# A change to a kernel

A Trainium2 kernel in raw Bass for eight cores. Each change is traced through the code before it is run; then its result is given, and at the end why.

## The inputs

From the reference program:

~~~python
D_MODEL = 2048
BATCH = 2
SEQ = 4096
DEPTH = 1
N_MEM = 256
ATT_HEAD_DIM = 128
ATT_WIDTH = D_MODEL // 2
ATT_HEADS = ATT_WIDTH // ATT_HEAD_DIM
MOBA_BLOCK = 256
MOBA_TOPK = 3
Q_CHUNK = 64
SGU_WIDTH = D_MODEL // 2
SGU_CHUNK = 128
SGU_GROUP_DIM = 128
SGU_GROUPS = SGU_WIDTH // SGU_GROUP_DIM
MEM_HEADS = 4
MEM_WIDTH = D_MODEL // 2
MEM_HEAD_DIM = MEM_WIDTH // MEM_HEADS
N_BRANCH = 3
DN_ALPHA = (2 * DEPTH) ** 0.25
DN_BETA = (8 * DEPTH) ** -0.25
LN_EPS = 1e-5
IN_WIDTHS = (ATT_WIDTH, ATT_WIDTH, ATT_WIDTH, ATT_WIDTH,
             SGU_WIDTH, SGU_WIDTH, SGU_WIDTH,
             MEM_WIDTH, MEM_WIDTH,
             N_BRANCH * D_MODEL)
def setup_inputs(seed: int = 0) -> dict:
    key = jax.random.key(seed)
    ks = jax.random.split(key, 32)
    def nrm(k, shape, fan_in, scale=1.0):
        return jax.random.normal(k, shape, jnp.float32) * (scale * fan_in ** -0.5)
    in_scales = (1.0, 1.0, DN_BETA, 1.0, DN_BETA, DN_BETA, 1.0, 1.0, 1.0, 1.0)
    w_in = jnp.concatenate([nrm(ks[10 + i], (D_MODEL, w), D_MODEL, sc)
                            for i, (w, sc) in enumerate(zip(IN_WIDTHS, in_scales))], axis=1)
    return {
        'x': jax.random.normal(ks[0], (BATCH, SEQ, D_MODEL), jnp.float32),
        'mem': jax.random.normal(ks[1], (BATCH, N_MEM, D_MODEL), jnp.float32),
        'w_in': w_in,
        'w_mem_k': nrm(ks[2], (D_MODEL, MEM_WIDTH), D_MODEL),
        'w_mem_v': nrm(ks[3], (D_MODEL, MEM_WIDTH), D_MODEL, DN_BETA),
        'w_s': nrm(ks[4], (SGU_GROUPS, SGU_CHUNK, SGU_CHUNK), SGU_CHUNK),
        'b_s': 1.0 + 0.1 * jax.random.normal(ks[5], (SGU_GROUPS, SGU_CHUNK), jnp.float32),
        'ln_v_g': 1.0 + 0.02 * jax.random.normal(ks[6], (SGU_WIDTH,), jnp.float32),
        'ln_v_b': 0.02 * jax.random.normal(ks[7], (SGU_WIDTH,), jnp.float32),
        'w_branch_attn': nrm(ks[8], (ATT_WIDTH, D_MODEL), ATT_WIDTH, DN_BETA),
        'w_branch_sgu': nrm(ks[9], (SGU_WIDTH, D_MODEL), SGU_WIDTH, DN_BETA),
        'w_branch_mem': nrm(ks[20], (MEM_WIDTH, D_MODEL), MEM_WIDTH, DN_BETA),
        'w_out': nrm(ks[21], (D_MODEL, D_MODEL), D_MODEL, DN_BETA),
        'ln_g': 1.0 + 0.02 * jax.random.normal(ks[22], (D_MODEL,), jnp.float32),
        'ln_b': 0.02 * jax.random.normal(ks[23], (D_MODEL,), jnp.float32),
    }
~~~

## The kernel

This version passes the check below. Parts that the changes do not touch are left out, as marked.

~~~python
import concourse.bass as bass
import concourse.mybir as mybir
import numpy as np
from contextlib import ExitStack
from concourse.bass_utils import run_bass_kernel_spmd
F32 = mybir.dt.float32
BF16 = mybir.dt.bfloat16
AF = mybir.ActivationFunctionType
ALU = mybir.AluOpType
AX = mybir.AxisListType
BIGM = 1.0e4
SCALE_A = 128.0 ** -0.5
# ... lines 13 to 15 left out
KB = 1024
class Sem:
    def __init__(self, handle, name, counts):
        self.handle, self.name, self.n = handle, name, 0
        self.known = counts.get(name)
        self.now = {}
    def up(self, *event, by=1):
        self.n += by
        self.now[event] = self.n
        return by
# ... lines 26 to 30 left out
    def wait_ge(self, sem, *event):
        v = sem.value(event)
        if v > self.past.get(sem.name, 0):
            self.h.wait_ge(sem.handle, v)
            self.past[sem.name] = v
class Banks:
    def __init__(self, known):
        self.known, self.now, self.emptied, self.turn = known, {}, {}, {}
    def take(self, pe, ring, tile, *emptied_by):
        i = self.turn.get(ring, 0)
        self.turn[ring] = i + 1
        bank = ring[i % len(ring)]
        for sem, *event in self.emptied.get(bank, ()):
            pe.wait_ge(sem, *event)
        self.emptied[bank] = emptied_by
        self.now[tile] = bank
        return bank
    def of(self, *tile):
        return self.known[tile] if self.known else 0
def attention_units():
    units = []
    for half in range(2):
# ... lines 53 to 65 left out
UNITS = attention_units()
NU = len(UNITS)
# ... lines 68 to 76 stand in the diff
def build(counts, places):
    nc = bass.Bass("TRN2", target_bir_lowering=False)
    di = lambda name, shape: nc.dram_tensor(name, shape, F32, kind="ExternalInput").ap()
# ... lines 80 to 97 left out
    lng_d = di("lng", [1, 2048])
    lnb_d = di("lnb", [1, 2048])
# ... lines 100 to 109 stand in the diff
        def sem(name):
            s = Sem(st.enter_context(nc.semaphore(name)), name, counts)
            sems.append(s)
            return s
# ... lines 114 to 120 stand in the diff
        trib = sbt("trib", [128, 128], BF16)
        past_s = sbt("past_s", [128, 8, 16], F32)
        pm1 = sbt("pm1", [128, 8, 16], F32)
# ... lines 124 to 131 stand in the diff
        otmp = sbt("otmp", [128, 512], F32)
        bst = sbt("bst", [128, 8, 4, 6], F32)
        mvs = sbt("mvs", [128, 8, 2], F32)
        rstd = sbt("rstd", [128, 8], F32)
        nmr = sbt("nmr", [128, 8], F32)
        PS = [st.enter_context(nc.psum_tensor("ps%d" % i, [128, 512], F32)) for i in range(8)]
        def P(kb, n, dt=BF16):
            o = int(kb * 512)
            return R_P[:, o:o + n] if dt == BF16 else R_P[:, o:o + 2 * n].bitcast(F32)
        xT = R_XT[:, :].rearrange("p (k t) -> p k t", k=16)
# ... lines 142 to 166 stand in the diff
        sm = P(48, 128, F32).rearrange("p (t n) -> p t n", t=8)
        sel = P(48.5, 128, F32).rearrange("p (t n) -> p t n", t=8)
# ... lines 169 to 178 stand in the diff
        szc = [P(8 + 4 * i, 2048).rearrange("p (c t) -> p c t", c=2) for i in range(2)]
        gate = [P(16 + 4 * i, 1024, F32) for i in range(3)]
        wbr_sb = [[P(44 + 6 * p + 2 * br, 1024).rearrange("p (k n) -> p k n", k=8) for br in range(3)] for p in range(2)]
        m0, m1 = rden[:], otmp[:]
        wo_at = [[P(0, 8192), P(28, 8192), P(72, 6144), R_XT[:, 0:8192]][q].rearrange("p (k n) -> p k n", n=512) for q in range(4)]
# ... lines 184 to 188 left out
        l_ident, l_tri, l_trilf, l_wst, l_bs, l_memT = [sem("l_" + n) for n in "ident tri trilf wst bs memT".split()]
        l_past, l_addc, l_lnvg, l_lnvb, l_lng, l_lnb = [sem("l_" + n) for n in "past addc lnvg lnvb lng lnb".split()]
        l_xo = [sem("l_xo%d" % i) for i in range(9)]
        l_vg = [[sem("l_vg%d%d" % (half, i)) for i in range(9 - half)] for half in range(2)]
        l_wk = [sem("l_wk%d" % i) for i in range(8)]
        l_va = [[sem("l_va%d%d" % (i, j)) for j in range(2)] for i in range(2)]
        l_xc = [sem("l_xc%d" % i) for i in range(2)]
        l_ws = [sem("l_ws%d" % i) for i in range(4)]
        l_kt = [sem("l_kt%d" % i) for i in range(2)]
        l_vh = [sem("l_vh%d" % i) for i in range(2)]
# ... lines 199 to 214 stand in the diff
        dve_c, dve_kv, dve_sel, dve_msk, dve_fin, dve_ln, dve_mix, dve_mem, dve_mrg, dve_o, dve_vg = [
            sem("dve_" + n) for n in "c kv sel msk fin ln mix mem mrg o vg".split()]
# ... lines 217 to 227 left out
        for i, (n, c, _) in enumerate(W):
# ... lines 229 to 234 left out
        ALL8, SCORES, SIDE, PAIR = tuple(range(8)), (4, 5, 6, 7), (4, 5, 6, 7, 3), (6, 7)
        def pool_program(h):
# ... lines 237 to 288 left out
            def load_wo(q):
                for j in range(2):
# ... lines 291 to 294 left out
                    elif q == 2:
# ... lines 296 to 298 left out
            for c in range(4):
# ... lines 300 to 306 stand in the diff
            for fc in range(1, 16):
# ... lines 308 to 310 left out
                if fc in (3, 6, 9):
                    e.wait_ge(pe_mem, "pv", 3, 1, 1)
# ... lines 313 to 316 left out
        def sp_program(h):
            e = Engine(h)
            def load_kt(hd):
                h.dma_start(out=kt_sb[hd % 2], in_=kT_d[hd]).then_inc(l_kt[hd % 2].handle, l_kt[hd % 2].up(hd, by=16))
            def load_vh(hd):
                h.dma_start(out=vh_sb[hd % 2], in_=v_d[hd]).then_inc(l_vh[hd % 2].handle, l_vh[hd % 2].up(hd, by=16))
            def load_mask(hd, g):
                if hd >= 1:
                    e.wait_ge(dve_msk, hd - 1, max(i for i, u in enumerate(UNITS) if any(k[0] == g for k, _, _ in u[2])))
                e.wait_ge(st_sel, hd)
                src = sel_d[hd].rearrange("(n t) q -> n (t q)", t=8)[2 * g:2 * g + 2, 128 * g:1024].partition_broadcast(128)
                dst = mask[:, m_off[g]:m_off[g] + 2 * m_w[g]].rearrange("p (a w) -> p a w", a=2)
                h.dma_start(out=dst, in_=src).then_inc(l_mask[g].handle, l_mask[g].up(hd, by=16))
# ... lines 330 to 332 left out
            h.dma_start(out=lnvg_b, in_=lnvg_d.partition_broadcast(128)).then_inc(l_lnvg.handle, l_lnvg.up(by=16))
            h.dma_start(out=lnvb_b, in_=lnvb_d.partition_broadcast(128)).then_inc(l_lnvb.handle, l_lnvb.up(by=16))
# ... lines 335 to 339 left out
                h.dma_start(out=kT_d[hd][:, 0:1024], in_=kso[hd % 4]).then_inc(st_ko[hd % 4].handle, st_ko[hd % 4].up(hd, by=16))
# ... lines 341 to 346 stand in the diff
                e.wait_ge(act_kv, "k", g, 6)
                e.wait_ge(dve_kv, "k", g, 7)
                p0 = 1024 + 384 * g
                h.dma_start(out=kT_d[:, :, p0:p0 + 384].rearrange("h d t -> d h t"), in_=kst[g % 2]).then_inc(st_k[g % 2].handle, st_k[g % 2].up(g, by=16))
# ... lines 351 to 356 stand in the diff
                        s.handle, s.up(g, by=16))
                    if g == 7 and half == 0:
# ... lines 359 to 365 left out
                        h.dma_start(out=bsb, in_=bs_d.partition_broadcast(128)).then_inc(l_bs.handle, l_bs.up(by=16))
                        store_sel(h, e, 0)
                        for m in range(3):
                            load_mask(0, m)
            for half in range(2):
                e.wait_ge(st_vo[half])
# ... lines 372 to 411 stand in the diff
                    for br in range(3):
                        e.wait_ge(pe_br, 15, 1, br)
                h.dma_start(out=rr[tt], in_=xown[tt]).then_inc(l_rr[tt].handle, l_rr[tt].up(tt, by=16))
                if tt == 2:
                    h.dma_start(out=lng_b, in_=lng_d.partition_broadcast(128)).then_inc(l_lng.handle, l_lng.up(by=16))
                    h.dma_start(out=lnb_b, in_=lnb_d.partition_broadcast(128)).then_inc(l_lnb.handle, l_lnb.up(by=16))
            for tt in range(8):
                sl = tt % 6
                for j, cs in enumerate(PIECES[tt]):
                    e.wait_ge(dve_o, "y", tt, j)
                    s = st_out[sl][j]
                    h.dma_start(out=out_d[tt][:, cs], in_=rr[sl][:, cs]).then_inc(s.handle, s.up(tt, by=16))
# ... lines 424 to 430 left out
        def store_sel(h, e, hd):
            e.wait_ge(dve_sel, hd, "selT")
            h.dma_start(out=sel_d[hd], in_=selT).then_inc(st_sel.handle, st_sel.up(hd, by=16))
        def pe_program(h):
# ... lines 435 to 441 left out
            for part, pairs in enumerate(VG_PARTS):
                k0, k1 = 2 * pairs[0], 2 * pairs[-1] + 1
# ... lines 444 to 479 left out
            def proj(ring, name, c, half, ks=range(16)):
                sl = slot_of[name, c]
                if ks[0] == 0:
                    e.wait_ge(l_ws[sl], name, c)
                    if name in ("q", "qc"):
                        who = (act_kv if half == 0 else dve_kv, name, c, half)
                    else:
                        who = (act_proj, name, c, half)
                    bank_of[name] = banks.take(e, ring, (name, c, half), who)
                for kc in ks:
                    i = h.matmul(PS[bank_of[name]][:, :], lhsT=ws[sl][:, kc, :], rhs=xT[:, kc, half * 512:(half + 1) * 512], start=kc == 0, stop=kc == 15)
                if ks[-1] == 15:
                    i.then_inc(pe_proj.handle, pe_proj.up(name, c, half))
# ... lines 493 to 553 left out
            def score(hd, ui):
# ... lines 555 to 557 left out
                for (g, r), x0, x1 in UNITS[ui][2]:
                    k = k_pos(g, r) * 128
                    i = h.matmul(PS[b][:, c:c + x1 - x0], lhsT=kt_sb[hd % 2][:, k:k + 128], rhs=qT[hd % 2][:, x0:x1], start=True, stop=True)
                    c += x1 - x0
                i.then_inc(pe_att.handle, pe_att.up("s", hd, ui))
            def pv(hd, ui):
                half, g, parts = UNITS[ui]
# ... lines 565 to 621 stand in the diff
                    proj(SCORES, "z", nxt, 1)
# ... lines 623 to 631 left out
            def pv_c(hc, half, mt):
# ... lines 633 to 641 left out
                i = h.matmul(PS[2][:, :], lhsT=onesb[:], rhs=p, start=mt == 0, stop=mt == 1)
                i.then_inc(pe_mem.handle, pe_mem.up("pv", hc, half, mt))
# ... lines 644 to 649 stand in the diff
                for half in range(2):
                    for mt in range(2):
                        score_c(hc, half, mt)
                        proj(SIDE, *side[half], mt)
# ... lines 654 to 687 left out
        def act_program(h):
# ... lines 689 to 700 left out
            for hd in range(8):
# ... lines 702 to 704 left out
                h.copy(out=kso[hd % 4][:, 0:512], in_=PS[banks.of("ko", hd, 0)][:, :]).then_inc(act_kv.handle, act_kv.up("ko", hd))
# ... lines 706 to 708 left out
            for half in range(2):
# ... lines 710 to 716 stand in the diff
                    e.wait_ge(pe_att, "s", hd - 2, NU - 1)
                e.wait_ge(pe_proj, "q", hd, 0)
                h.copy(out=qT[hd % 2][:, 0:512], in_=PS[banks.of("q", hd, 0)][:, :]).then_inc(act_kv.handle, act_kv.up("q", hd, 0))
            def gated(name, c, dst, func):
                for half in range(2):
                    e.wait_ge(pe_proj, name, c, half)
                    h.activation(out=dst[:, half * 512:(half + 1) * 512], in_=PS[banks.of(name, c, half)][:, :], func=func).then_inc(
                        act_proj.handle, act_proj.up(name, c, half))
            for g in range(8):
# ... lines 726 to 732 left out
                for hd in range(0, 8, 2):
# ... lines 734 to 736 left out
                    h.copy(out=kst[g % 2][:, hd, :], in_=PS[banks.of("k", g, hd)][:, 0:384]).then_inc(act_kv.handle, act_kv.up("k", g, hd))
                e.wait_ge(dve_c, "wcb")
                e.wait_ge(pe_proj, "mk", g, 1)
                h.copy(out=mkT[:, g, :], in_=PS[banks.of("mk", g)][:, 0:256]).then_inc(act_mem.handle, act_mem.up("mk", g))
# ... lines 741 to 743 left out
                h.copy(out=mvt[g % 2], in_=PS[banks.of("mv", g)][:, 0:256]).then_inc(act_mem.handle, act_mem.up("mv", g))
                for half in range(2):
                    for t in range(3):
                        if KV_ON_ACT(t, half):
# ... lines 748 to 754 stand in the diff
            gated("zg", 0, szg, AF.Silu)
            gated("u", 0, gu, AF.Gelu_apprx_tanh)
            for half in range(2):
                e.wait_ge(st_v[0][half], 6)
            gated("z", 0, sz[0], AF.Silu)
            def qc_in(c):
                hc = c // 2
                if hc >= 2:
                    e.wait_ge(pe_mem, "s", hc - 2, 1, 1)
                elif hc == 0:
                    e.wait_ge(dve_mix, 7, 1, "y")
                e.wait_ge(pe_proj, "qc", c, 0)
                h.copy(out=qc[hc % 2][:, c % 2, 0:512], in_=PS[banks.of("qc", c, 0)][:, :]).then_inc(act_kv.handle, act_kv.up("qc", c, 0))
            for hd in range(8):
                nxt = hd + 1
                for ui, (half, g, parts) in enumerate(UNITS):
# ... lines 771 to 783 stand in the diff
                e.wait_ge(dve_mix, hd, 1, "y")
                gated("zg", nxt, szg, AF.Silu)
                gated("u", nxt, gu, AF.Gelu_apprx_tanh)
                if hd >= 1:
                    e.wait_ge(dve_fin, hd - 1, 1, "y")
# ... lines 789 to 794 left out
            def exp_c(hc, half, mt):
                k = hc * 4 + half * 2 + mt
# ... lines 797 to 803 stand in the diff
            def gate_in(br, fc, half):
                if fc >= 1:
                    e.wait_ge(dve_mrg, fc - 1, half, "m%d" % br)
                e.wait_ge(pe_proj, "g%d" % br, fc, half)
# ... lines 808 to 814 stand in the diff
                c = 2 * hc + 2
# ... lines 816 to 842 left out
                h.activation(out=rstd[:, tt:tt + 1], in_=mvs[:, tt, 1:2], func=AF.Sqrt, bias=LN_EPS, scale=1.0).then_inc(act_ln.handle, act_ln.up("o", tt))
# ... lines 844 to 849 stand in the diff
                        v = gv[:, tt, half * 512:(half + 1) * 512]
# ... lines 851 to 855 left out
                        h.tensor_tensor(out=v, in0=PS[banks.of("vg", part, tt, half)][:, :], in1=v, op=ALU.add).then_inc(dve_vg.handle, dve_vg.up(part, tt, half))
# ... lines 857 to 885 left out
            for hd in range(8):
                for half in range(2):
# ... lines 888 to 895 left out
                    h.reduce_sum(out=kms[:, hd, 16 * half:16 * half + 16:4], in_=ps[:, :].rearrange("p (a b) -> p a b", a=4), axis=AX.X).then_inc(
                        dve_kv.handle, dve_kv.up("kor", hd, half))
                norm_v(hd)
            for half in range(2):
# ... lines 900 to 906 stand in the diff
                    e.wait_ge(pe_att, "s", hd - 2, NU - 1)
                e.wait_ge(pe_proj, "q", hd, 1)
                h.tensor_copy(out=qT[hd % 2][:, 512:1024], in_=PS[banks.of("q", hd, 1)][:, :]).then_inc(dve_kv.handle, dve_kv.up("q", hd, 1))
# ... lines 910 to 913 left out
            def past_scores(hd):
                up = lambda what: dve_sel.up(hd, what)
                e.wait_ge(pe_att, "sb", hd)
# ... lines 917 to 941 left out
            def turned_sel(hd):
                if hd >= 1:
                    e.wait_ge(st_sel, hd - 1)
                e.wait_ge(pe_att, "selT", hd)
                h.tensor_copy(out=selT, in_=PS[banks.of("selT", hd)][:, 0:64].bitcast(BF16)).then_inc(dve_sel.handle, dve_sel.up(hd, "selT"))
            def memory_v(c):
                e.wait_ge(pe_mem, "mvT", c)
                h.tensor_copy(out=mvv[:, :, c * 128:(c + 1) * 128], in_=PS[banks.of("mvT", c)][:, 0:128].bitcast(BF16).rearrange("p (a b) -> p a b", a=2)).then_inc(
                    dve_mem.handle, dve_mem.up("mv", c))
            for g in range(8):
                if g == 7:
                    q_in(0)
                if g < 2:
                    for i in range(4):
# ... lines 956 to 961 stand in the diff
                    if hd % 2 == 1:
# ... lines 963 to 967 left out
                    h.reduce_sum(out=kms[:, hd, 4 * g + 1:4 * g + 4], in_=ps[:, 0:384].rearrange("p (a b) -> p a b", a=3), axis=AX.X).then_inc(
                        dve_kv.handle, dve_kv.up("kr", g, hd))
                if g == 7:
# ... lines 971 to 973 left out
                    h.tensor_scalar(out=kmb[:], in0=kmt[:], scalar1=1.0 / 256.0, scalar2=None, op0=ALU.mult).then_inc(dve_kv.handle, dve_kv.up("kmb"))
                for half in range(2):
                    for t in range(3):
# ... lines 977 to 980 left out
                        if not KV_ON_ACT(t, half):
# ... lines 982 to 988 stand in the diff
            def mixed(g):
                for hb in range(2):
                    cs = slice(hb * 512, (hb + 1) * 512)
                    up = lambda what: dve_mix.up(g, hb, what)
# ... lines 993 to 998 left out
                    h.tensor_tensor(out=mtmp.rearrange("p (a b) -> p a b", a=4), in0=PS[banks.of("mix", g, hb)][:, :].rearrange("p (a b) -> p a b", a=4),
                                    in1=bsb[:, g * 128:(g + 1) * 128].unsqueeze(1).broadcast_to([128, 4, 128]), op=ALU.add).then_inc(dve_mix.handle, up("b"))
# ... lines 1001 to 1009 left out
            def seen(hd, ui):
                half, g, parts = UNITS[ui]
# ... lines 1012 to 1020 left out
                for n, ((kg, r), x0, x1) in enumerate(parts):
# ... lines 1022 to 1025 left out
                    if two:
                        v = p[:, c:c + 2 * w].rearrange("p (a b) -> p a b", a=2)
                        m = mask[:, o:o + w].unsqueeze(1).broadcast_to([128, 2, w])
                    else:
                        v, m = p[:, c:c + w], mask[:, o:o + w]
# ... lines 1031 to 1060 stand in the diff
                    e.wait_ge(pe_mem, "s", hc - 2, 1, 1)
                elif hc == 0:
                    e.wait_ge(dve_mix, 7, 1, "y")
                e.wait_ge(pe_proj, "qc", c, 1)
                h.tensor_copy(out=qc[hc % 2][:, c % 2, 512:1024], in_=PS[banks.of("qc", c, 1)][:, :]).then_inc(dve_kv.handle, dve_kv.up("qc", c, 1))
            for hd in range(8):
# ... lines 1067 to 1099 stand in the diff
                e.wait_ge(pe_mem, "pv", hc, half, 1)
                if half == 1:
                    e.wait_ge(dve_mem, hc, 0, "y1")
                elif hc >= 1:
                    e.wait_ge(dve_mem, hc - 1, 1, "y1")
                else:
                    e.wait_ge(dve_fin, 7, 1, "y")
                h.reciprocal(out=rden[:], in_=PS[2][:, :]).then_inc(dve_mem.handle, up("r"))
                e.wait_ge(dve_mem, hc, half, "r")
                for dc in range(2):
                    if dc == 1:
                        e.wait_ge(dve_mem, hc, half, "y0")
                    h.tensor_tensor(out=otmp[:], in0=PS[dc][:, :], in1=rden[:], op=ALU.mult).then_inc(dve_mem.handle, up("o%d" % dc))
# ... lines 1113 to 1141 left out
            for tt, q in O_ORDER:
                r = rr[tt % 6]
                cs = slice(q * 512, (q + 1) * 512)
# ... lines 1145 to 1166 left out
        with nc.Block() as block:
            @block.sync
            def _(h):
                sp_program(h)
            @block.scalar
            def _(h):
                act_program(h)
            @block.vector
            def _(h):
                dve_program(h)
            @block.gpsimd
            def _(h):
                pool_program(h)
            @block.tensor
            def _(h):
                pe_program(h)
        return nc, {s.name: s.now for s in sems}, banks.now
def build_program():
    _, counts, places = build({}, {})
# ... lines 1186 to 1197 left out
    _CONST.update(ident=np.eye(128, dtype=np.float32), tril=(s <= t).astype(np.float32))
# ... lines 1199 to 1246 left out
def kernel(**inputs):
# ... lines 1248 to 1253 left out
    for c in range(8):
        b, own, _ = _core_rows(c)
# ... lines 1256 to 1259 left out
~~~

## The check

Each version is built for the chip and then run in the instruction-level simulator with its race detector on. The run must end, and the outputs must be finite and agree with the reference within bounds. A version can fail by a data race, a semaphore race, a deadlock, NaN or inf, wrong values, a read of memory that it has not written, or a refusal by the build. The simulator fills memory that was never written with NaN and refuses most reads of bytes that still belong to an earlier tile.

## Change 1, to the kernel above

~~~diff
--- before.py
+++ after.py
@@ -68,9 +68,21 @@
 LAST = {half: max(i for i, u in enumerate(UNITS) if u[0] == half) for half in range(2)}
 FIRST = {half: min(i for i, u in enumerate(UNITS) if u[0] == half) for half in range(2)}
 LAG = 4
-GROUP_ENDS = (11, 23, 39)
-def group_of(ui):
-    return sum(ui > end for end in GROUP_ENDS)
+VW = 132
+def out_place(t):
+    return (2, 129 * (t // 4)) if t % 4 == 3 else (t // 4, 129 * (t % 4))
+def out_steps():
+    first, last = {}, {}
+    for ui, (half, _, parts) in enumerate(UNITS):
+        for n, (_, x0, x1) in enumerate(parts):
+            for t in range(x0 // 128, x1 // 128):
+                first.setdefault((half, out_place(t)[0]), (ui, n, t))
+                last[half, out_place(t)[0]] = (ui, n, t)
+    return set(first.values()), set(last.values())
+OUT_FIRST, OUT_LAST = out_steps()
+SIDE_0 = {ui: 2 if ui % 2 == 0 and ui < 10 else 1 for ui in range(11)}
+SIDE_1 = {ui: 2 if ui % 2 == 1 and ui < 22 else 1 for ui in range(13, 24)}
+SIDE_2 = {ui: 2 if ui < 38 else 1 for ui in range(31, 40)}
 WARM = 48
 def k_pos(g, r):
     return g if r == 0 else 8 + 3 * g + r - 1
@@ -100,10 +112,8 @@
     ident_d = di("ident", [128, 128])
     out_d = nc.dram_tensor("out", [8, 128, 2048], F32, kind="ExternalOutput").ap()
     kT_d = nc.dram_tensor("kT_scr", [8, 128, 4096], BF16).ap()
-    v_d = nc.dram_tensor("v_scr", [8, 128, 32, 128], BF16).ap()
+    v_d = nc.dram_tensor("v_scr", [8, 128, 32, VW], BF16).ap()
     sel_d = nc.dram_tensor("sel_scr", [8, 128, 128], BF16).ap()
-    den_d = nc.dram_tensor("den_scr", [8, 2, 4, 512], F32).ap()
-    rec_d = nc.dram_tensor("rec_scr", [8, 2, 512], F32).ap()
     with ExitStack() as st:
         sbt = lambda name, shape, dt: st.enter_context(nc.sbuf_tensor(name, shape, dt))
         sems = []
@@ -114,7 +124,7 @@
         banks = Banks(places)
         R_XT = sbt("R_XT", [128, 16 * KB], BF16)
         R_Y = sbt("R_Y", [128, 24 * KB], BF16)
-        R_MG = sbt("R_MG", [128, 16 * KB], BF16)
+        R_MG = sbt("R_MG", [128, 8 * KB + 2 * 32 * VW], BF16)
         R_P = sbt("R_P", [128, 42 * KB], BF16)
         identb = sbt("identb", [128, 128], BF16)
         onesb = sbt("onesb", [128, 128], BF16)
@@ -124,8 +134,7 @@
         addc = sbt("addc_s", [128, 8, 16], F32)
         kms = sbt("kms", [128, 8, 32], F32)
         kmt = sbt("kmt", [128, 8, 16], F32)
-        dq = sbt("dq", [32, 2, 4, 16], F32)
-        rq = sbt("rq", [32, 2, 2, 16], F32)
+        rsum = sbt("rsum", [128, 2, 4], F32)
         kmb = sbt("kmb", [128, 8, 16], BF16)
         wcb = sbt("wcb", [128, 8, 128], BF16)
         rden = sbt("rden", [128, 512], F32)
@@ -142,25 +151,26 @@
         Y = R_Y[:, :].rearrange("p (c t) -> p c t", c=24)
         wk_at = lambda hd: R_Y[:, (0 if hd < 4 else 8192) + hd * 2048:(0 if hd < 4 else 8192) + (hd + 1) * 2048].rearrange("p (k n) -> p k n", k=16)
         wk_sb = [wk_at(hd) for hd in range(8)]
-        wB = R_MG[:, :].rearrange("p (h k n) -> p h k n", h=2, k=16)
-        merged = R_MG[:, :].rearrange("p (c t) -> p c t", c=16)
+        wB = R_MG[:, 0:16 * KB].rearrange("p (h k n) -> p h k n", h=2, k=16)
+        merged = R_MG[:, 0:16 * KB].rearrange("p (c t) -> p c t", c=16)
         ws = [P(60 + 4 * i, 2048).rearrange("p (k n) -> p k n", k=16) for i in range(4)]
         gv = P(0, 8192, F32).rearrange("p (t c) -> p t c", t=8)
         lnvg_b, lnvb_b, vn0 = P(60, 1024, F32), P(64, 1024, F32), P(68, 1024, F32)
         wst = P(76, 1024, F32).rearrange("p (g t) -> p g t", g=8)
         trilf = P(80, 128, F32)
         kso = [P(32 + 2 * i, 1024) for i in range(4)]
-        vso = P(40, 8192).rearrange("p (h t d) -> p h t d", h=8, t=8)
+        vso = P(40, 64 * VW).rearrange("p (h t d) -> p h t d", h=8, t=8)
         xc = [P(12 * i, 6144).rearrange("p (k t) -> p k t", k=16) for i in range(2)]
         kst = [P(32 + 6 * i, 3072).rearrange("p (h t) -> p h t", h=8) for i in range(2)]
-        vst = [P(44 + 6 * i, 3072).rearrange("p (h t d) -> p h t d", h=8, t=3) for i in range(2)]
+        vst = [P(44 + 6.1875 * i, 24 * VW).rearrange("p (h t d) -> p h t d", h=8, t=3) for i in range(2)]
         memT = P(24, 4096).rearrange("p (k m) -> p k m", k=16)
         m_w = [1024 - 128 * g for g in range(8)]
         m_off = [2 * sum(m_w[:g]) for g in range(8)]
         mask = P(0, 9216)
         bsb = P(24, 1024, F32)
         mvt = [otmp[:, 128 * i:128 * i + 128].bitcast(BF16) for i in range(2)]
-        pT = [P(kb, 512) for kb in (*range(28, 40), *range(18, 22))]
+        pT = [P(kb, 512) for kb in (*range(28, 40), *range(18, 21))]
+        identf = P(21, 128, F32)
         NP = len(pT)
         gu, szg = P(40, 1024), P(42, 1024)
         sz = [P(44 + 2 * i, 1024) for i in range(2)]
@@ -169,10 +179,10 @@
         top8 = P(49, 64, F32).rearrange("p (t e) -> p t e", t=8)
         selb, selT = P(49.25, 128), P(49.5, 128)
         mtmp = P(50, 512, F32)
-        dsb = [P(52 + 2 * i, 512, F32) for i in range(2)]
-        qT = [P(56 + 2 * i, 1024) for i in range(2)]
+        otok = [P(52 + 2 * i, 512, F32).rearrange("p (t d) -> p t d", t=4) for i in range(2)]
+        qT = [P(58 - 2 * i, 1024) for i in range(2)]
         kt_sb = [R_MG[:, i * 4096:(i + 1) * 4096] for i in range(2)]
-        vh_sb = [R_MG[:, 8192 + i * 4096:8192 + (i + 1) * 4096].rearrange("p (n d) -> p n d", n=32) for i in range(2)]
+        vh_sb = [R_MG[:, 8 * KB + i * 32 * VW:8 * KB + (i + 1) * 32 * VW].rearrange("p (n d) -> p n d", n=32) for i in range(2)]
         mkT = P(76, 2048).rearrange("p (c m) -> p c m", c=8)
         mvv = P(80, 2048).rearrange("p (t c) -> p t c", t=2)
         qc = [P(kb, 2048).rearrange("p (c t) -> p c t", c=2) for kb in (40, 4)]
@@ -199,16 +209,13 @@
         l_mask = [sem("l_mask%d" % g) for g in range(8)]
         l_wbr = [[sem("l_wbr%d%d" % (p, br)) for br in range(3)] for p in range(2)]
         l_wo = [[sem("l_wo%d%d" % (q, j)) for j in range(2)] for q in range(4)]
-        l_den = [sem("l_den%d" % i) for i in range(2)]
-        l_rec = [sem("l_rec%d" % i) for i in range(2)]
+        l_identf = sem("l_identf")
         l_rr = [sem("l_rr%d" % i) for i in range(6)]
         st_ko = [sem("st_ko%d" % i) for i in range(4)]
         st_vo = [sem("st_vo%d" % i) for i in range(2)]
         st_k = [sem("st_k%d" % i) for i in range(2)]
         st_v = [[sem("st_v%d%d" % (i, j)) for j in range(2)] for i in range(2)]
         st_sel = sem("st_sel")
-        st_den = [sem("st_den%d" % i) for i in range(2)]
-        st_rec = [sem("st_rec%d" % i) for i in range(2)]
         st_out = [[sem("st_out%d%d" % (i, j)) for j in range(4 if i == 1 else 2)] for i in range(6)]
         pe_kv, pe_proj, pe_att, pe_mix, pe_mem, pe_br, pe_o = [sem("pe_" + n) for n in "kv proj att mix mem br o".split()]
         act_kv, act_proj, act_exp, act_ln, act_mem, act_vg = [sem("act_" + n) for n in "kv proj exp ln mem vg".split()]
@@ -300,7 +307,7 @@
                 stream(("qc", 2 * c), ("qc", 2 * c + 1), ("zc", 2 * c), ("zc", 2 * c + 1))
                 if c == 1:
                     e.wait_ge(dve_fin, 7, 1, "y")
-                    e.wait_ge(pe_att, "pv", 7, group_of(NU - 1))
+                    e.wait_ge(pe_att, "pv", 7, NU - 1)
                     load_wbr(0)
                     load_wbr(1)
             stream(("g0", 0), ("g1", 0), ("g2", 0))
@@ -341,6 +348,7 @@
             for half in range(2):
                 e.wait_ge(act_kv, "vo", 6 if half == 0 else 7, half)
                 e.wait_ge(dve_kv, "vo", 7 if half == 0 else 6, half)
+                e.wait_ge(dve_c, "vso ones")
                 h.dma_start(out=v_d[4 * half:4 * half + 4, :, 0:8, :].rearrange("h p n d -> p h n d"), in_=vso[:, 4 * half:4 * half + 4]).then_inc(
                     st_vo[half].handle, st_vo[half].up(by=16))
             for g in range(8):
@@ -351,6 +359,7 @@
                 for half in range(2):
                     e.wait_ge(act_kv, "v", g, 2 if half == 0 else 1, half)
                     e.wait_ge(dve_kv, "v", g, 1 if half == 0 else 2, half)
+                    e.wait_ge(dve_c, "vst ones", g % 2)
                     n0 = 8 + 3 * g
                     s = st_v[g % 2][half]
                     h.dma_start(out=v_d[4 * half:4 * half + 4, :, n0:n0 + 3, :].rearrange("h p n d -> p h n d"), in_=vst[g % 2][:, 4 * half:4 * half + 4]).then_inc(
@@ -372,40 +381,19 @@
                 for p in range(2):
                     e.wait_ge(st_v[p][half], 6 + p)
             e.wait_ge(pe_kv, "v", 7, 2, 1)
+            h.dma_start(out=identf, in_=ident_d).then_inc(l_identf.handle, l_identf.up(by=16))
             load_vh(0)
             for g in range(3, 8):
                 load_mask(0, g)
-            def turn_sums(hd, half):
-                e.wait_ge(dve_fin, hd, half, "d")
-                s = st_den[half]
-                h.dma_start(out=den_d[hd, half], in_=dsb[half][0:128:32, :]).then_inc(s.handle, s.up(hd, by=16))
-                e.wait_ge(s, hd)
-                h.dma_start(out=dq[:, half], in_=den_d[hd, half].rearrange("j (p q) -> p j q", q=16)).then_inc(l_den[half].handle, l_den[half].up(hd, by=16))
-            def hand_round(hd, half):
-                e.wait_ge(dve_fin, hd, half, "r")
-                s = st_rec[half]
-                h.dma_start(out=rec_d[hd, half:half + 1].rearrange("o (p q) -> (o p) q", q=16), in_=rq[:, half, 1]).then_inc(s.handle, s.up(hd, by=16))
-                e.wait_ge(s, hd)
-                h.dma_start(out=dsb[half], in_=rec_d[hd, half].partition_broadcast(128)).then_inc(
-                    l_rec[half].handle, l_rec[half].up(hd, by=16))
-            for hd in range(8):
+            for hd in range(7):
                 nxt = hd + 1
-                turn_sums(hd, 0)
-                if nxt < 8:
-                    if hd >= 1:
-                        e.wait_ge(pe_att, "pv", hd - 1, group_of(NU - 1))
-                    load_kt(nxt)
-                    load_vh(nxt)
-                hand_round(hd, 0)
-                turn_sums(hd, 1)
-                if nxt < 8:
-                    store_sel(h, e, nxt)
-                    for g in range(3):
-                        load_mask(nxt, g)
-                hand_round(hd, 1)
-                if nxt < 8:
-                    for g in range(3, 8):
-                        load_mask(nxt, g)
+                if hd >= 1:
+                    e.wait_ge(pe_att, "pv", hd - 1, NU - 1)
+                load_kt(nxt)
+                load_vh(nxt)
+                store_sel(h, e, nxt)
+                for g in range(8):
+                    load_mask(nxt, g)
             e.wait_ge(pe_proj, "g2", 15, 1)
             for tt in range(6):
                 if tt == 2:
@@ -565,57 +553,51 @@
                 e.wait_ge(l_vh[hd % 2], hd)
                 if ui == FIRST[half]:
                     banks.take(e, (half,), ("o", hd, half), (dve_fin, hd, half, "o"))
+                    banks.take(e, (2,), ("o3", hd, half), (dve_fin, hd, half, "o3"))
                 e.wait_ge(dve_msk, hd, ui)
-                first, last = ui == FIRST[half], ui == LAST[half]
-                p, base = pT[(hd * NU + ui) % NP], 512 * half
+                p = pT[(hd * NU + ui) % NP]
                 c = 0
                 for n, ((kg, r), x0, x1) in enumerate(parts):
-                    end = last and n == len(parts) - 1
-                    h.matmul(PS[half][:, x0 - base:x1 - base], lhsT=vh_sb[hd % 2][:, k_pos(kg, r), :], rhs=p[:, c:c + x1 - x0], start=first and n == 0, stop=end)
-                    c += x1 - x0
-                if ui in GROUP_ENDS:
-                    sums(hd, GROUP_ENDS.index(ui))
-            def sums(hd, group):
-                u0, u1 = GROUP_ENDS[group - 1] + 1 if group else 0, GROUP_ENDS[group]
-                half = UNITS[u0][0]
-                base = 512 * half
-                if u0 == FIRST[half]:
-                    banks.take(e, (2,), ("d", hd, half), (dve_fin, hd, half, "d"))
-                for four in range(u0, u1 + 1, 4):
-                    for n in range(4):
-                        for j in range(4):
-                            _, g, parts = UNITS[four + j]
-                            if g is None and n == 0:
-                                x0, x1, c = base, base + 512, 0
-                            elif g is not None and n < len(parts):
-                                x0, x1, c = parts[n][1], parts[n][2], sum(b - a for _, a, b in parts[:n])
-                            else:
-                                continue
-                            p = pT[(hd * NU + four + j) % NP]
-                            i = h.matmul(PS[2][32 * j:32 * j + 32, x0 - base:x1 - base], lhsT=onesb[:, 0:32], rhs=p[:, c:c + x1 - x0],
-                                         start=four == FIRST[half] and n == 0, stop=four + 3 == LAST[half] and (g is None or n == len(parts) - 1))
-                i.then_inc(pe_att.handle, pe_att.up("pv", hd, group))
-            e.wait_ge(dve_c, "ones")
+                    for t in range(x0 // 128, x1 // 128):
+                        b, o = out_place(t)
+                        i = h.matmul(PS[b][:, o:o + 129], lhsT=p[:, c:c + 128], rhs=vh_sb[hd % 2][:, k_pos(kg, r), 0:129],
+                                     start=(ui, n, t) in OUT_FIRST, stop=(ui, n, t) in OUT_LAST)
+                        c += 128
+                i.then_inc(pe_att.handle, pe_att.up("pv", hd, ui))
+            def turn_out(ring, hd, half):
+                e.wait_ge(l_identf)
+                e.wait_ge(dve_fin, hd, half, "o")
+                e.wait_ge(dve_fin, hd, half, "o3")
+                b = banks.take(e, ring, ("oT", hd, half), (dve_fin, hd, half, "y"))
+                for t in range(4):
+                    i = h.transpose(out=PS[b][:, t * 128:(t + 1) * 128], in_=otok[half][:, t, :], identity=identf)
+                i.then_inc(pe_att.handle, pe_att.up("oT", hd, half))
+            def spread(ring, name, c, half, counts, ui):
+                if ui in counts:
+                    k0 = sum(n for u, n in counts.items() if u < ui)
+                    proj(ring, name, c, half, range(k0, k0 + counts[ui]))
             for hd in range(8):
                 nxt = hd + 1
                 early, late = (("q", nxt), ("zg", nxt)) if nxt < 8 else (("qc", 0), ("qc", 1))
                 for ui in range(NU):
                     score(hd, ui)
-                    if ui < 4:
-                        proj((3,), *early, 0, range(4 * ui, 4 * ui + 4))
-                    elif 6 <= ui < 22:
-                        proj((3,), *early, 1, range(ui - 6, ui - 5))
-                    elif ui == 27 and nxt < 8:
+                    spread((3,), *early, 0, SIDE_0, ui)
+                    spread((3,), *early, 1, SIDE_1, ui)
+                    spread((3,), *late, 0, SIDE_2, ui)
+                    if ui == 28 and nxt < 8:
                         block_scores((3,), nxt)
                     if ui >= LAG:
                         pv(hd, ui - LAG)
+                    if ui == 11 and hd >= 1:
+                        turn_out(SCORES, hd - 1, 1)
+                    if ui == 25:
+                        turn_out(SCORES, hd, 0)
                 for n in range(LAG):
-                    proj(SCORES, *late, 0, range(4 * n, 4 * n + 4))
+                    proj(SCORES, *late, 1, range(4 * n, 4 * n + 4))
                     pv(hd, NU - LAG + n)
-                proj(SCORES, *late, 1)
                 if nxt < 8:
+                    proj(SCORES, "u", nxt, 0)
                     transpose_sel(SCORES, nxt)
-                    proj(SCORES, "u", nxt, 0)
                     mix(SCORES, nxt)
                     proj(SCORES, "u", nxt, 1)
                     proj(SCORES, "z", nxt, 0)
@@ -644,6 +626,8 @@
             for c in range(2):
                 proj(SIDE, "zc", c, 0)
                 proj(SIDE, "zc", c, 1)
+                if c == 0:
+                    turn_out(SIDE, 7, 1)
             for hc in range(4):
                 c = 2 * hc + 2
                 side = [("qc", c), ("qc", c + 1), ("zc", c), ("zc", c + 1)] if hc < 3 else [("g0", 0), ("g1", 0), ("g2", 0)]
@@ -710,7 +694,7 @@
                 for tt in range(8):
                     if KV_ON_ACT(tt, half):
                         e.wait_ge(pe_kv, "vo", tt, half)
-                        h.copy(out=vso[:, 4 * half:4 * half + 4, tt, :], in_=PS[banks.of("vo", tt, half)][:, :].rearrange("p (a b) -> p a b", a=4)).then_inc(
+                        h.copy(out=vso[:, 4 * half:4 * half + 4, tt, 0:128], in_=PS[banks.of("vo", tt, half)][:, :].rearrange("p (a b) -> p a b", a=4)).then_inc(
                             act_kv.handle, act_kv.up("vo", tt, half))
             def q_in(hd):
                 if hd >= 2:
@@ -748,7 +732,7 @@
                             if g >= 2:
                                 e.wait_ge(st_v[g % 2][half], g - 2)
                             e.wait_ge(pe_kv, "v", g, t, half)
-                            h.copy(out=vst[g % 2][:, 4 * half:4 * half + 4, t, :], in_=PS[banks.of("v", g, t, half)][:, :].rearrange("p (a b) -> p a b", a=4)).then_inc(
+                            h.copy(out=vst[g % 2][:, 4 * half:4 * half + 4, t, 0:128], in_=PS[banks.of("v", g, t, half)][:, :].rearrange("p (a b) -> p a b", a=4)).then_inc(
                                 act_kv.handle, act_kv.up("v", g, t, half))
             e.wait_ge(st_k[0], 6)
             e.wait_ge(st_k[1], 7)
@@ -771,13 +755,16 @@
                     w = sum(x1 - x0 for _, x0, x1 in parts)
                     k = hd * NU + ui
                     if k >= NP:
-                        e.wait_ge(pe_att, "pv", (k - NP) // NU, group_of((k - NP) % NU))
+                        e.wait_ge(pe_att, "pv", (k - NP) // NU, (k - NP) % NU)
                     e.wait_ge(pe_att, "s", hd, ui)
                     h.activation(out=pT[k % NP][:, 0:w], in_=PS[banks.of("s", hd, ui)][:, 0:w], func=AF.Exp, scale=SCALE_A).then_inc(
                         act_exp.handle, act_exp.up(hd, ui))
-                    if ui == 3 and nxt < 8:
+                    if ui == 10 and nxt < 8:
+                        if nxt == 1:
+                            for half in range(2):
+                                e.wait_ge(st_v[1][half], 7)
                         q_in(nxt)
-                    if ui == 3 and nxt == 8:
+                    if ui == 10 and nxt == 8:
                         qc_in(0)
                 if nxt == 8:
                     break
@@ -797,7 +784,7 @@
                 if k >= 8:
                     e.wait_ge(pe_mem, "pv", hc - 2, half, mt)
                 else:
-                    e.wait_ge(pe_att, "pv", 7, group_of(NU - 1))
+                    e.wait_ge(pe_att, "pv", 7, NU - 1)
                 e.wait_ge(pe_mem, "s", hc, half, mt)
                 h.activation(out=pT[k % 8], in_=PS[banks.of("sc", hc, half, mt)][:, :], func=AF.Exp, scale=SCALE_C).then_inc(
                     act_mem.handle, act_mem.up(hc, half, mt))
@@ -808,7 +795,7 @@
                 h.activation(out=gate[br][:, half * 512:(half + 1) * 512], in_=PS[banks.of("g%d" % br, fc, half)][:, :], func=AF.Sigmoid).then_inc(
                     act_proj.handle, act_proj.up("g%d" % br, fc, half))
             qc_in(1)
-            e.wait_ge(pe_att, "pv", 7, group_of(NU - 1))
+            e.wait_ge(pe_att, "pv", 7, NU - 1)
             zc_in(0)
             zc_in(1)
             for hc in range(4):
@@ -844,6 +831,7 @@
         def dve_program(h):
             e = Engine(h)
             h.memset(onesb[:], 1.0).then_inc(dve_c.handle, dve_c.up("ones"))
+            h.memset(vso[:, :, :, 128:VW], 1.0).then_inc(dve_c.handle, dve_c.up("vso ones"))
             for part in range(1, 5):
                 for half in range(2):
                     for tt in range(8):
@@ -900,7 +888,7 @@
                 for tt in range(8):
                     if not KV_ON_ACT(tt, half):
                         e.wait_ge(pe_kv, "vo", tt, half)
-                        h.tensor_copy(out=vso[:, 4 * half:4 * half + 4, tt, :], in_=PS[banks.of("vo", tt, half)][:, :].rearrange("p (a b) -> p a b", a=4)).then_inc(
+                        h.tensor_copy(out=vso[:, 4 * half:4 * half + 4, tt, 0:128], in_=PS[banks.of("vo", tt, half)][:, :].rearrange("p (a b) -> p a b", a=4)).then_inc(
                             dve_kv.handle, dve_kv.up("vo", tt, half))
             def q_in(hd):
                 if hd >= 2:
@@ -956,6 +944,7 @@
                         e.wait_ge(st_ko[i], 4 + i)
                     for half in range(2):
                         e.wait_ge(st_vo[half])
+                    h.memset(vst[g][:, :, :, 128:VW], 1.0).then_inc(dve_c.handle, dve_c.up("vst ones", g))
                 for hd in range(8):
                     ps = PS[banks.of("k", g, hd)]
                     e.wait_ge(pe_kv, "k", g, hd)
@@ -982,7 +971,7 @@
                             if g >= 2:
                                 e.wait_ge(st_v[g % 2][half], g - 2)
                             e.wait_ge(pe_kv, "v", g, t, half)
-                            h.tensor_copy(out=vst[g % 2][:, 4 * half:4 * half + 4, t, :], in_=PS[banks.of("v", g, t, half)][:, :].rearrange("p (a b) -> p a b", a=4)).then_inc(
+                            h.tensor_copy(out=vst[g % 2][:, 4 * half:4 * half + 4, t, 0:128], in_=PS[banks.of("v", g, t, half)][:, :].rearrange("p (a b) -> p a b", a=4)).then_inc(
                                 dve_kv.handle, dve_kv.up("v", g, t, half))
                         if g == 7 and (t, half) == (0, 1):
                             turned_sel(0)
@@ -1031,30 +1020,26 @@
                     c += 2 * w if two else w
                     end = c == sum(b - a for _, a, b in parts)
                     h.tensor_tensor(out=v, in0=v, in1=m, op=ALU.mult).then_inc(dve_msk.handle, dve_msk.up(hd, ui) if end else dve_msk.up(hd, ui, n))
-            def take_sums(hd, half):
-                e.wait_ge(pe_att, "pv", hd, group_of(LAST[half]))
+            def divide(hd, half):
+                up = lambda what: dve_fin.up(hd, half, what)
+                o3 = 129 * half
+                e.wait_ge(pe_att, "pv", hd, LAST[half])
+                h.reciprocal(out=rsum[:, half, 0:3], in_=PS[half][:, 128:387:129]).then_inc(dve_fin.handle, up("r"))
+                h.reciprocal(out=rsum[:, half, 3:4], in_=PS[2][:, o3 + 128:o3 + 129]).then_inc(dve_fin.handle, up("r3"))
                 if hd >= 1:
-                    e.wait_ge(dve_fin, hd - 1, half, "o")
-                h.tensor_copy(out=dsb[half], in_=PS[2][:, :]).then_inc(dve_fin.handle, dve_fin.up(hd, half, "d"))
-            def invert_sums(hd, half):
-                if hd >= 1:
-                    e.wait_ge(st_rec[half], hd - 1)
-                e.wait_ge(l_den[half], hd)
-                h.reduce_sum(out=rq[:, half, 0], in_=dq[:, half].rearrange("p j q -> p q j"), axis=AX.X).then_inc(dve_fin.handle, dve_fin.up(hd, half, "q"))
-                e.wait_ge(dve_fin, hd, half, "q")
-                h.reciprocal(out=rq[:, half, 1], in_=rq[:, half, 0]).then_inc(dve_fin.handle, dve_fin.up(hd, half, "r"))
-            def finish(hd, half):
+                    e.wait_ge(pe_att, "oT", hd - 1, half)
+                e.wait_ge(dve_fin, hd, half, "r")
+                h.tensor_tensor(out=otok[half][:, 0:3, :], in0=PS[half][:, 0:387].rearrange("p (t d) -> p t d", t=3)[:, :, 0:128],
+                                in1=rsum[:, half, 0:3].unsqueeze(2).broadcast_to([128, 3, 128]), op=ALU.mult).then_inc(dve_fin.handle, up("o"))
+                e.wait_ge(dve_fin, hd, half, "r3")
+                h.tensor_scalar(out=otok[half][:, 3, :], in0=PS[2][:, o3:o3 + 128], scalar1=rsum[:, half, 3:4], scalar2=None, op0=ALU.mult).then_inc(
+                    dve_fin.handle, up("o3"))
+            def gate_out(hd, half):
                 cs = slice(half * 512, half * 512 + 512)
-                e.wait_ge(pe_att, "pv", hd, group_of(LAST[half]))
-                e.wait_ge(l_rec[half], hd)
-                if half == 1:
-                    e.wait_ge(dve_fin, hd, 0, "y")
-                elif hd >= 1:
-                    e.wait_ge(dve_fin, hd - 1, 1, "y")
-                h.tensor_tensor(out=otmp[:], in0=PS[half][:, :], in1=dsb[half], op=ALU.mult).then_inc(dve_fin.handle, dve_fin.up(hd, half, "o"))
-                e.wait_ge(dve_fin, hd, half, "o")
                 e.wait_ge(act_proj, "z", hd, 1)
-                h.tensor_tensor(out=Y[:, hd, cs], in0=otmp[:], in1=sz[hd % 2][:, cs], op=ALU.mult).then_inc(dve_fin.handle, dve_fin.up(hd, half, "y"))
+                e.wait_ge(pe_att, "oT", hd, half)
+                h.tensor_tensor(out=Y[:, hd, cs], in0=PS[banks.of("oT", hd, half)][:, :], in1=sz[hd % 2][:, cs], op=ALU.mult).then_inc(
+                    dve_fin.handle, dve_fin.up(hd, half, "y"))
             def qc_in(c):
                 hc = c // 2
                 if hc >= 2:
@@ -1067,33 +1052,32 @@
                 nxt = hd + 1
                 for ui in range(NU):
                     seen(hd, ui)
-                    if ui == LAST[0] + LAG:
-                        take_sums(hd, 0)
-                    if ui == 22 and nxt < 8:
+                    if ui == 1 and hd >= 1:
+                        divide(hd - 1, 1)
+                    if ui == 11 and hd >= 1:
+                        gate_out(hd - 1, 1)
+                    if ui == 17:
+                        divide(hd, 0)
+                    if ui == 24 and nxt < 8:
                         q_in(nxt)
-                    if ui == 22 and nxt == 8:
+                    if ui == 24 and nxt == 8:
                         qc_in(0)
-                    if ui == 10 and hd >= 1:
-                        finish(hd - 1, 1)
+                    if ui == 26:
+                        gate_out(hd, 0)
                     if nxt < 8:
-                        if ui == 36:
+                        if ui == 29:
                             past_scores(nxt)
                         elif ui == 38:
                             three_best(nxt)
                         elif ui == 39:
                             seen_blocks(nxt)
-                invert_sums(hd, 0)
-                take_sums(hd, 1)
                 if nxt < 8:
                     turned_sel(nxt)
-                else:
-                    qc_in(1)
-                finish(hd, 0)
-                invert_sums(hd, 1)
-                if nxt < 8:
                     mixed(nxt)
                 else:
-                    finish(hd, 1)
+                    divide(hd, 1)
+                    qc_in(1)
+                    gate_out(hd, 1)
             def finish_c(hc, half):
                 hs = slice(half * 512, (half + 1) * 512)
                 up = lambda what: dve_mem.up(hc, half, what)
~~~

### Trace

1. The diff in order.
- Constants: `GROUP_ENDS` and `group_of` go. `VW = 132`, `out_place`, `OUT_FIRST`/`OUT_LAST` and `SIDE_0/1/2` come.
- DRAM: `v_d` rows widen to 132; `den_d` and `rec_d` go.
- SBUF: `R_MG` grows; `dq` and `rq` become `rsum`; `vso`, `vst`, `vh_sb` widen; `pT` loses a slot to `identf`; `dsb` becomes `otok`; the `qT` order swaps.
- Semaphores: `l_den`, `l_rec`, `st_den`, `st_rec` go; `l_identf` comes.
- SP: waits for the ones columns, an `identf` load, no trips for the sums.
- PE: `pv` takes P as lhsT and writes banks 0/1 and 2; `turn_out` and `spread` are added; `sums` goes.
- ACT: `pT` waits per unit; `q_in` moves to unit 10.
- DVE: memsets of ones, `divide`, `gate_out`, new unit numbers for the side work.

2. PSUM columns. `out_place` gives t = 0,1,2 to bank 0 at 0, 129, 258; t = 4,5,6 to bank 1 at the same columns; t = 3 to bank 2 at 0; t = 7 to bank 2 at 129. The widest end is 258+129 = 387, inside 512. The sum is column 128 of each block, and `128:387:129` gives 128, 257, 386. These agree.

3. Do several groups in one bank lose partial sums? `OUT_FIRST` holds one (ui, n, t) per (half, bank), so only the first matmul in a bank starts. The Trainium skill's PSUM page says `first_mm` clears bits over the whole bank and leaves data, and that a later flagless write overwrites where the bit is clear. Blocks 129 and 258 then open by overwriting. Half 1's start in bank 2 clears half 0's bits, but half 0's t = 3 is complete by then and its data stays. Values close, provided DVE's read of bank 2 is kept apart from half 1's write, which step 7 examines.

4. Widened buffers. `vso` is 64*132 = 8448 elements from element 20480 to 28928; `ws` starts at 60*512 = 30720. `vst[0]` is 3168 elements from 22528, ending at 25696; `vst[1]` starts at int(50.1875*512) = 25696 and ends at 28864, also below 30720. `vh_sb` runs 8192 to 16640 in `R_MG`, whose width is 8192+8448 = 16640. All fit. `R_MG` gains 512 bytes per partition; `dq` (512) and `rq` (256) leave and `rsum` adds 32, so the named tensors shrink.

5. Who writes columns 128 to 131? `memset(vso[:, :, :, 128:VW], 1.0)` and the two `vst` memsets do; SP waits `"vso ones"` and `"vst ones", g % 2` before storing. Copies write only `0:128`, so the ones survive every g. The `vst` memsets follow the DVE waits on `st_ko` and `st_vo` for the reused region. `identf` at P(21) spans 10752 to 11008; `pT` now ends at P(20)+512 = 10752. Its load follows the `st_v` waits. This closes.

6. Which units belong to which half? The old code gives it: `sums` walks fours in groups ending at 11, 23 and 39, takes one half per group, and stops at `four+3 == LAST[half]`. Widths `1024 - 128 * g` with four r values give half 1 sixteen full 512-column pieces from g = 0..3, plus the same triangle that half 0 has. A triangle holds 4*(512+384+256+128) = 5120 columns, at least ten units, so half 1 has at least 26. Half 0 therefore ends at 11, not 23: 12 units, then 28, total 40. So LAST[0] = 11 and FIRST[1] = 12.
A cross-check: `divide(hd, 0)` at unit 17 waits for `pv` LAST[0] = 11, issued by PE in trip 15.

7. Is bank 2 released in time for half 1? In `pv`, at `ui == FIRST[half]`, PE runs `banks.take(e, (2,), ("o3", hd, half), (dve_fin, hd, half, "o3"))`. `take` waits on what empties the previous tile in the bank. For hd = 0, half 1, the previous tile is ("o3", 0, 0), so the wait is on `dve_fin, 0, 0, "o3"`. In DVE order the increments of `dve_fin` are r = 1, r3 = 2, o = 3, o3 = 4, so PE waits for at least 4. No earlier printed PE wait on `dve_fin` in hd 0 covers it: `turn_out(…, hd, 0)` stands at unit 25, and the unit-11 call needs hd >= 1. The wait is emitted.

8. Where does that wait stand on PE? The loop does `score(hd, ui)`, the spreads, then `pv(hd, ui - LAG)` with LAG = 4.
- Trip 15: score 15, then pv 11, the last of half 0.
- Trip 16: score 16, then pv 12, which is FIRST[1]. The wait of step 7 is here.
- Trip 17: score 17, reached only after pv 12's wait has passed.

9. Where does DVE produce `"o3"`? Its loop does `seen(hd, ui)` first and `divide(hd, 0)` only `if ui == 17`, so `seen(0, 17)` comes before it. `seen` multiplies `pT` of unit 17 in place by the mask. ACT writes that tile after `e.wait_ge(pe_att, "s", hd, ui)`, that is after score 17. The line in `seen` that waits on `act_exp` lies in lines 1012 to 1020, left out, but the in-place product needs that tile in a kernel that passes the race detector.

10. Can score 17 slip ahead of the wait? Score 17 is a later instruction of PE's one program, and the wait blocks that stream; the TensorE page allows only weight loads to be pulled ahead, while matmuls stay in order. So PE at pv 12 needs DVE's `"o3"`, DVE needs exp 17, ACT needs score 17, and score 17 stands behind pv 12. Each edge is in program order, so the cycle is independent of timing. The old kernel escaped it: its `take_sums(hd, 0)` ran at unit 15, and bank 2 was next taken after pv 23, in trip 27.

11. Other places, briefly. Bank 1 for half 1 waits on `(hd - 1, 1, "o")`, made at DVE unit 1, ahead of need. `turn_out` for half 0 at PE unit 25 needs `divide` at DVE unit 17, and `gate_out` at DVE unit 26 follows it. The side counts sum to 16: SIDE_0 has five 2s and six 1s, SIDE_1 five 2s and six 1s, SIDE_2 seven 2s and two 1s. `h.transpose` takes F32 `otok` and F32 `identf` into F32 PSUM, which agree in dtype.

12. Weighing. Layout, ones columns and accumulation flags hold. The cycle of steps 7 to 10 arises in head 0 on every schedule, before any output is written, and nothing printed lies on a path around it. The forecast is a hang at pv 12 of the first head, with the unseen `act_exp` wait in `seen` as the only inferred edge.

Verdict before the run: it deadlocks (chance of passing: 4 in 100).

### Result

The version deadlocked.

~~~text
DeadlockException: Deadlock detected!
simulate(): machine quiescent with 5 timeline(s) still parked — deadlock:
  Core 0: DVE waits for ACT, ACT waits for PE, PE waits for DVE.
  Core 0: DVE is stuck at I-2526 (EventSemaphore, just before kernel.py:1022): act_exp (Sem225) is 17 and must be >= 18. ACT I-726 (Activation, kernel.py:760) would add 1, but comes 1 instruction after I-725, where ACT is stuck; 302 more instructions would add to it.
  Core 0: ACT is stuck at I-725 (EventSemaphore, just before kernel.py:760): pe_att (Sem218) is 31 and must be >= 33. PE I-8365 (Matmult, kernel.py:563) would add 1, but comes 5 instructions after I-8360, where PE is stuck; 640 more instructions would add to it.
  Core 0: PE is stuck at I-8360 (EventSemaphore, just before kernel.py:563): dve_fin (Sem233) is 0 and must be >= 4. DVE I-2529 (Reciprocal, kernel.py:1027) would add 1, but comes 3 instructions after I-2526, where DVE is stuck; 79 more instructions would add to it.
  Core 0: SP is stuck at I-190 (EventSemaphore, just before kernel.py:421): dve_sel (Sem231) is 14 and must be >= 28. DVE I-2567 (TensorTensor, kernel.py:910) would add 1, but comes 41 instructions after I-2526, where DVE is stuck; 97 more instructions would add to it.
  Core 0: PL is stuck at I-4546 (EventSemaphore, just before kernel.py:277): pe_proj (Sem217) is 105 and must be >= 106. PE I-8419 (Matmult, kernel.py:478) would add 1, but comes 59 instructions after I-8360, where PE is stuck; 182 more instructions would add to it.
~~~

## Trying a fix

Steps 7 to 10 found it: PE waits at pv 12 for `dve_fin` 4 (now 0), ACT for `pe_att` 33 (score 17), DVE for `act_exp` 18. The divide must precede unit 17; `LAST[0] + LAG`, unit 15, pairs it with pv 11. SP and Pool follow.

~~~diff
--- before.py
+++ after.py
@@ -1057,5 +1057,5 @@
                     if ui == 11 and hd >= 1:
                         gate_out(hd - 1, 1)
-                    if ui == 17:
+                    if ui == LAST[0] + LAG:
                         divide(hd, 0)
                     if ui == 24 and nxt < 8:
~~~

At unit 15 DVE needs only score 15 and pv 11, both ahead of pv 12 on PE, so `"o3"` arrives. Divide for half 1 at unit 1, the transposes at 11 and 25 and the bank 3 work at 13, 28 and 31 recount free of cycles. The risk is a race the hang hid: the longer `vst[0]` now reaches into `mtmp`, and the waits there are left out. Chance of passing: 77 in 100.

The patched version passed the check.

The run confirms that the hang is gone and the outputs agree; the patched version was not run on a chip. It cures the fault and keeps the change, giving up two units of delay before DVE waits for pv 11. "The divide must precede unit 17" is too strong: issuing pv 12 after score 17 would break the cycle too. The forecast's race over `vst[0]` and `mtmp`, which rested on left-out waits, did not show.

## Why change 1 failed

Each engine's program runs in order, and the TensorE page lets only weight loads be pulled ahead of matmuls. So a producer may need nothing that the waiting engine issues behind its wait. The old `take_sums(hd, 0)` kept this by standing at `LAST[0] + LAG`, well before bank 2 was taken again. Change 1 takes bank 2 again already at pv 12, in trip 16, and puts its release at unit 17, behind `seen(0, 17)`, which needs score 17. A chip would hang too (not run).

The trace in hindsight. Steps 7 to 10 decided it, and the message confirms their edges.

Step 6 deduced `LAST[0]` = 11 and `FIRST[1]` = 12 from the removed code because the unit list is left out; the counts of the message agree. Step 9 inferred the `act_exp` wait inside `seen` from left-out lines; the message shows it.

The failing run stopped before any output, so it did not compare the values that rest on the layout, accumulation and ones columns of steps 2 to 5. The patched version leaves them as they were, and its outputs passed the check.

To carry over. When a pipelined loop gains a bank wait on another engine's result, compare the trip in which the waiter sits with the trip in which the producer runs, and check that the producer needs nothing issued after the waiter.
